# Per-group handshakes for the overflow quads, and a rebalanced start of the expert loop

A Trainium2 kernel in raw Bass, reviewed for correctness before it was run.

## The reference

~~~python
import math
import jax, jax.numpy as jnp
from jax import lax
import numpy as np
D_MODEL = 1024
BATCH = 1
SEQ = 1024
DEPTH = 1
CHUNK = 64
D_MIX = D_MODEL
D_CONV = D_MIX // 2
CONV_GROUPS = 8
CONV_WIDTH = 31
HEAD_DIM = 64
N_HEADS = (D_MIX - D_CONV) // HEAD_DIM
N_KV = 2
GROUP = N_HEADS // N_KV
WINDOW = 128
WINDOW_CHUNKS = WINDOW // CHUNK
IN_COLS = 2 * D_CONV + N_HEADS * HEAD_DIM + 2 * N_KV * HEAD_DIM
N_EXPERTS = 32
TOP_K = 4
D_FF = D_MODEL
SWIGLU_LIMIT = 7.0
SWIGLU_ALPHA = 1.702
EXPERT_BLOCK = 128
EPS = 1e-5
kernel_name = "hybrid_conformer_swa_sink_moe_block"
def rms_norm(x, g):
    xf = x.astype(jnp.float32)
    y = xf * lax.rsqrt(jnp.mean(xf * xf, axis=-1, keepdims=True) + EPS)
    return (y * g.astype(jnp.float32)).astype(x.dtype)
def layer_norm(x, g, b):
    xf = x.astype(jnp.float32)
    mu = jnp.mean(xf, axis=-1, keepdims=True)
    var = jnp.mean(jnp.square(xf - mu), axis=-1, keepdims=True)
    y = (xf - mu) * lax.rsqrt(var + EPS)
    return (y * g.astype(jnp.float32) + b.astype(jnp.float32)).astype(x.dtype)
def conformer_conv_group(a, conv_w, conv_b, ln_g, ln_b):
    val, gate = a[..., :D_CONV], a[..., D_CONV:]
    z = val * jax.nn.sigmoid(gate)
    z = lax.conv_general_dilated(
        z, conv_w[:, None, :].astype(z.dtype), window_strides=(1,),
        padding=[(CONV_WIDTH - 1, 0)],
        dimension_numbers=("NWC", "WIO", "NWC"),
        feature_group_count=D_CONV) + conv_b
    z = layer_norm(z, ln_g, ln_b)
    return jax.nn.silu(z)
def swa_sink_attention(q, k, v, q_norm_g, k_norm_g, sinks):
    B, S, _ = q.shape
    NC = S // CHUNK
    q = rms_norm(q.reshape(B, S, N_HEADS, HEAD_DIM), q_norm_g)
    k = rms_norm(k.reshape(B, S, N_KV, HEAD_DIM), k_norm_g)
    q = q.reshape(B, NC, CHUNK, N_KV, GROUP, HEAD_DIM)
    k = k.reshape(B, NC, CHUNK, N_KV, HEAD_DIM)
    v = v.reshape(B, NC, CHUNK, N_KV, HEAD_DIM)
    def band(t):
        parts = []
        for j in range(WINDOW_CHUNKS - 1, -1, -1):
            shifted = jnp.concatenate([jnp.zeros_like(t[:, :j]), t[:, :NC - j]], axis=1) if j > 0 else t
            parts.append(shifted)
        return jnp.concatenate(parts, axis=2)
    kb, vb = band(k), band(v)
    scale = 1.0 / math.sqrt(HEAD_DIM)
    s = jnp.einsum("bnqhgd,bnkhd->bnhgqk", q, kb,
                   preferred_element_type=jnp.float32) * scale
    chunk_id = jnp.arange(NC)[:, None]
    key_chunk_offset = (WINDOW_CHUNKS - 1) - jnp.arange(WINDOW)[None, :] // CHUNK
    valid = chunk_id >= key_chunk_offset
    s = jnp.where(valid[None, :, None, None, None, :], s, jnp.finfo(jnp.float32).min)
    sink = sinks.astype(jnp.float32).reshape(N_KV, GROUP)[None, None, :, :, None, None]
    m = jnp.maximum(jnp.max(s, axis=-1, keepdims=True), sink)
    e = jnp.exp(s - m)
    p = e / (jnp.sum(e, axis=-1, keepdims=True) + jnp.exp(sink - m))
    o = jnp.einsum("bnhgqk,bnkhd->bnqhgd", p.astype(vb.dtype), vb)
    return o.reshape(B, S, N_HEADS * HEAD_DIM)
def clamped_swiglu_expert(xb, w1, b1, w2, b2):
    h = xb @ w1 + b1
    x_glu = jnp.minimum(h[..., :D_FF], SWIGLU_LIMIT)
    x_lin = jnp.clip(h[..., D_FF:], -SWIGLU_LIMIT, SWIGLU_LIMIT)
    act = x_glu * jax.nn.sigmoid(SWIGLU_ALPHA * x_glu) * (x_lin + 1.0)
    return act @ w2 + b2
def moe(xf, router_w, router_b, w1, b1, w2, b2):
    T, D = xf.shape
    logits = (xf @ router_w).astype(jnp.float32) + router_b.astype(jnp.float32)
    top_val, top_idx = lax.top_k(logits, TOP_K)
    gates = jax.nn.softmax(top_val, axis=-1)
    A = T * TOP_K
    e_flat = top_idx.reshape(A)
    order = jnp.argsort(e_flat, stable=True)
    e_sorted = e_flat[order]
    counts = jnp.bincount(e_flat, length=N_EXPERTS)
    start = jnp.cumsum(counts) - counts
    padded = (counts + EXPERT_BLOCK - 1) // EXPERT_BLOCK * EXPERT_BLOCK
    pad_end = jnp.cumsum(padded)
    pad_start = pad_end - padded
    dest_sorted = pad_start[e_sorted] + (jnp.arange(A) - start[e_sorted])
    n_blocks = -(-A // EXPERT_BLOCK) + N_EXPERTS
    P = n_blocks * EXPERT_BLOCK
    slot_token = jnp.zeros((P,), jnp.int32).at[dest_sorted].set((order // TOP_K).astype(jnp.int32))
    block_expert = jnp.minimum(
        jnp.searchsorted(pad_end, jnp.arange(n_blocks) * EXPERT_BLOCK, side="right"),
        N_EXPERTS - 1)
    def run_block(args):
        tok, e = args
        return clamped_swiglu_expert(xf[tok], w1[e], b1[e], w2[e], b2[e])
    ys = lax.map(run_block, (slot_token.reshape(n_blocks, EXPERT_BLOCK), block_expert))
    ys = ys.reshape(P, D)
    dest = jnp.zeros((A,), jnp.int32).at[order].set(dest_sorted.astype(jnp.int32))
    y_assign = ys[dest].reshape(T, TOP_K, D)
    return jnp.einsum("tk,tkd->td", gates.astype(y_assign.dtype), y_assign)
def setup_inputs(seed: int = 0) -> dict:
    key = jax.random.key(seed)
    ks = jax.random.split(key, 20)
    f32 = jnp.float32
    nrm = lambda k, shape, s: jax.random.normal(k, shape, f32) * s
    return {
        "x": nrm(ks[0], (BATCH, SEQ, D_MODEL), 1.0),
        "norm1_g": 1.0 + nrm(ks[1], (D_MODEL,), 0.02),
        "w_in": nrm(ks[2], (D_MODEL, IN_COLS), D_MODEL ** -0.5),
        "conv_w": nrm(ks[3], (CONV_WIDTH, D_CONV), CONV_WIDTH ** -0.5),
        "conv_b": nrm(ks[4], (D_CONV,), 0.02),
        "conv_ln_g": 1.0 + nrm(ks[5], (D_CONV,), 0.02),
        "conv_ln_b": nrm(ks[6], (D_CONV,), 0.02),
        "q_norm_g": 1.0 + nrm(ks[7], (HEAD_DIM,), 0.02),
        "k_norm_g": 1.0 + nrm(ks[8], (HEAD_DIM,), 0.02),
        "sinks": nrm(ks[9], (N_HEADS,), 1.0),
        "w_out": nrm(ks[10], (D_MIX, D_MODEL), D_MIX ** -0.5),
        "norm2_g": 1.0 + nrm(ks[11], (D_MODEL,), 0.02),
        "router_w": nrm(ks[12], (D_MODEL, N_EXPERTS), D_MODEL ** -0.5),
        "router_b": nrm(ks[13], (N_EXPERTS,), 0.01),
        "w1": nrm(ks[14], (N_EXPERTS, D_MODEL, 2 * D_FF), D_MODEL ** -0.5),
        "b1": nrm(ks[15], (N_EXPERTS, 2 * D_FF), 0.02),
        "w2": nrm(ks[16], (N_EXPERTS, D_FF, D_MODEL), D_FF ** -0.5),
        "b2": nrm(ks[17], (N_EXPERTS, D_MODEL), 0.02),
    }
def reference(x, norm1_g, w_in, conv_w, conv_b, conv_ln_g, conv_ln_b, q_norm_g,
              k_norm_g, sinks, w_out, norm2_g, router_w, router_b, w1, b1, w2, b2):
    B, S, D = x.shape
    h = x
    for _ in range(DEPTH):
        u = rms_norm(h, norm1_g)
        proj = u @ w_in
        c0 = 2 * D_CONV
        c1 = c0 + N_HEADS * HEAD_DIM
        c2 = c1 + N_KV * HEAD_DIM
        conv_out = conformer_conv_group(proj[..., :c0], conv_w, conv_b, conv_ln_g, conv_ln_b)
        attn_out = swa_sink_attention(proj[..., c0:c1], proj[..., c1:c2], proj[..., c2:],
                                      q_norm_g, k_norm_g, sinks)
        mixed = jnp.concatenate([conv_out, attn_out], axis=-1)
        h = h + mixed @ w_out
        v = rms_norm(h, norm2_g).reshape(B * S, D)
        h = h + moe(v, router_w, router_b, w1, b1, w2, b2).reshape(B, S, D)
    return h
_drawn_inputs = setup_inputs
def setup_inputs(seed=0):
    import zlib
    import numpy as np
    out = dict(_drawn_inputs(seed))
    spreads = {}
    factors = {'q_norm_g': 6.055, 'k_norm_g': 3.577, 'sinks': 4.121, 'b1': 5.498, 'b2': 6.289}
    for name, (base, spread) in spreads.items():
        noise = np.random.default_rng([zlib.crc32(name.encode()), seed]).standard_normal(out[name].shape)
        drawn = base * np.exp(spread * noise) if base else spread * noise
        out[name] = __import__('jax').numpy.asarray(drawn.astype(out[name].dtype))
    for name, factor in factors.items():
        out[name] = (out[name] * factor).astype(out[name].dtype)
    return out
~~~

## The kernel before

This version passed the check below.

Parts that the change does not touch are left out, as marked.

~~~python
from contextlib import ExitStack
import numpy as np
import concourse.bass as bass
from concourse import mybir
P = 128
SEQ, D = 1024, 1024
NT = SEQ // P
KD = D // P
D_CONV, WIDTH = 512, 31
CT = D_CONV // P
PAD = WIDTH - 1
HD, NH, NKV = 64, 8, 2
GROUP = NH // NKV
QKV = NH * HD + 2 * NKV * HD
CHUNK = 64
WIN = 3 * CHUNK
NE, TOPK, FF = 32, 4, 1024
MT = FF // P
SLOTS = 256
WIDTHS = [128, 136, 144, 152, 176, 192, 256]
QG_ROWS = 32
QUADS = (SLOTS - P) // QG_ROWS
TQ = 64
QMAX = NE + SEQ * TOPK // SLOTS
QROW = D // 4 + NE
ROW = 4 * QROW
LIMIT, ALPHA, EPS = 7.0, 1.702, 1e-5
NEG = -1.0e30
HALF = 512
BANK_PAIRS = ((0, 2), (1, 3))
def hybrid_block(nc, x, norm1_g, w_in, conv_w, conv_b, conv_ln_g, conv_ln_b, q_norm_g, k_norm_g, sinks,
                 w_out, norm2_g, router_w, router_b, w1, b1, w2, b2, out):
    f32, bf16, i32, u32 = mybir.dt.float32, mybir.dt.bfloat16, mybir.dt.int32, mybir.dt.uint32
    ALU, ACT, AX = mybir.AluOpType, mybir.ActivationFunctionType, mybir.AxisListType
# ... lines 35 to 37 left out
    rows_d = nc.dram_tensor("token_rows", [SEQ, ROW], f32, kind="Internal").ap()
    quads_d = rows_d.rearrange("s (q c) -> (s q) c", q=4)
    out_q = out2.rearrange("s (q c) -> (s q) c", q=4)
    with ExitStack() as ctx:
        ctx.enter_context(nc.allow_non_contiguous_dma(reason="small constants"))
        def sb(name, shape, dt=f32):
            return ctx.enter_context(nc.sbuf_tensor(name, shape, dt))
        def sem(name):
            return ctx.enter_context(nc.semaphore(name))
        KW = 256
# ... lines 48 to 77 left out
        S = part(9.5, NH, WIN)
# ... lines 79 to 179 left out
        def col(c):
            return cols[:, c:c + 1]
        bank = [ctx.enter_context(nc.psum_tensor(f"bank{b}", [P, HALF], f32)) for b in range(8)]
        x_in = [sem(f"x_in{t}") for t in range(NT)]
# ... lines 184 to 204 left out
        vt_mm, vt_ev, lg_mm, lg_neg, eg_ready, gate_ready, mask_ready, lt_mm, lt_ev, fold_ready = (
            sem(n) for n in ("vt_mm", "vt_ev", "lg_mm", "lg_neg", "eg_ready", "gate_ready", "mask_ready", "lt_mm", "lt_ev",
                             "fold_ready"))
        y_ready = sem("y_ready")
        row_out = [sem(f"row_out{i}") for i in range(2)]
        h_out = [sem(f"h_out{i}") for i in range(4)]
        early_mm = sem("early_mm")
        rank_mm, diag_ready, tab_mm, tab_ready = (sem(n) for n in ("rank_mm", "diag_ready", "tab_mm", "tab_ready"))
        w1_in = [sem(f"w1_in{c}") for c in range(2)]
        w2_in = [sem(f"w2_in{c}") for c in range(2)]
        oh_ready, idx_mm, idx_ready = sem("oh_ready"), sem("idx_mm"), sem("idx_ready")
        gath_in = [sem(f"gath_in{h}") for h in range(2)]
        first_tok_ready = sem("first_tok_ready")
        quad_in, g2_in, spots_ready, spread_mm, idx_q_ready = (sem(n) for n in (
            "quad_in", "g2_in", "spots_ready", "spread_mm", "idx_q_ready"))
        xt_mm, xt_ev, cur_ready = sem("xt_mm"), sem("xt_ev"), sem("cur_ready")
        hid_mm, hid_free, g1_ready, sg_ready, sg_free, act_ready = (sem(n) for n in (
            "hid_mm", "hid_free", "g1_ready", "sg_ready", "sg_free", "act_ready"))
        yt_mm, yt_ev, yq_mm, yq_ev, yq_ready = (sem(n) for n in ("yt_mm", "yt_ev", "yq_mm", "yq_ev", "yq_ready"))
        added, quad_added, all_landed = sem("added"), sem("quad_added"), sem("all_landed")
        pool_past = sem("pool_past")
        dve_own, act_own, pool_own, dve_loop = sem("dve_own"), sem("act_own"), sem("pool_own"), sem("dve_loop")
        N_ROWS, N_SMALL = 10, 4
        ATTN = range(NT)
        EARLY, UNITS = 2, 2 * CT
        def unit_of(s):
            return EARLY + s if EARLY + s < UNITS else None
        block = ctx.enter_context(nc.Block())
        def store_rows(sp, t):
# ... lines 234 to 237 left out
        def expert(w, e):
            return w[e] if isinstance(e, int) else w[ds(e, 1), :, :].rearrange("e a b -> (e a) b")
        def load_w1(sp, c, e):
            src = expert(w1, e)
            for side in range(2):
                lo = side * FF + c * HALF
                sp.dma_start(w1_sb[:, :, lo:lo + HALF],
                             src[:, lo:lo + HALF].rearrange("(k p) n -> p k n", p=P)).then_inc(w1_in[c], 16)
        def load_w2(sp, c, e):
            src = expert(w2, e)
            sp.dma_start(w2_sb[:, :, c * HALF:(c + 1) * HALF],
                         src[:, c * HALF:(c + 1) * HALF].rearrange("(k p) n -> p k n", p=P)).then_inc(w2_in[c], 16)
        def load_b2(sp, e):
            src = b2[e:e + 1, :] if isinstance(e, int) else b2[ds(e, 1), :]
            sp.dma_start(b2_rows, src.to_broadcast([P, D])).then_inc(b2_in, 16)
            for j in range(4):
                sp.dma_start(b2_q[j * QG_ROWS:(j + 1) * QG_ROWS, :],
                             src[:, j * (D // 4):(j + 1) * (D // 4)].to_broadcast([QG_ROWS, D // 4])).then_inc(b2_in, 16)
        @block.sync
        def _(sp):
# ... lines 258 to 281 left out
            for dst, src in as_rows:
                sp.dma_start(dst, src).then_inc(rows_in, 16)
            load_x(range(4, NT))
            for dst, src in small:
                sp.dma_start(dst, src).then_inc(small_in, 16)
            load_cv(1, P, D_CONV - P)
            sp.dma_start(w_qkv, w_in[:, 2 * D_CONV:].rearrange("(k p) n -> p k n", p=P)).then_inc(wqkv_in, 16)
# ... lines 289 to 313 left out
            for h in range(2):
                sp.wait_ge(gath_in[h], 16)
            for c in range(2):
                load_w2(sp, c, 0)
            load_b2(sp, 0)
            sp.wait_ge(tab_ready, 1)
            n_pass = sp.value_load(tabI[0:1, 3 * TQ:3 * TQ + 1], min_val=NE, max_val=QMAX)
            with sp.Fori(1, n_pass) as q:
                e = sp.value_load(tabI[0:1, ds(q, 1)], min_val=0, max_val=NE - 1)
                for c in range(2):
                    sp.wait_ge(hid_mm, q * MT + (4 * c + 4 - MT))
                    load_w1(sp, c, e)
                for c in range(2):
                    sp.wait_ge(yt_mm, q * 2 + (c - 1))
                    if c == 0:
                        sp.wait_ge(yq_mm, q)
                    load_w2(sp, c, e)
                sp.wait_ge(y_ready, q)
                load_b2(sp, e)
        def turned_bank(g):
            return bank[g] if g < KD else bank[4 + g % 4]
        def mixed_bank(t):
            return 6 if t == 0 else 2 * (t % 2)
        def quad_bank(g):
            return bank[3 + 4 * (g // 2)], (g % 2) * (D // 4)
        def older_bank(s):
            return 5 if s == NT - 1 else 2
        def o_bank(s):
            return 4 if s == NT - 1 else 3
        def gather_first(pool):
            pool.wait_ge(idx_ready, 1)
            pool.sem_inc(pool_past, 1)
            for h in range(2):
                pool.indirect_dma_start(out=gath[:, h, :], out_offset=None, in_=rows_d,
                                        in_offset=bass.IndirectOffsetOnAxis(ap=idx_next[:, h:h + 1], axis=0)
                                        ).then_inc(gath_in[h], 16)
        def gather_quads(pool, groups):
            pool.sem_inc(pool_past, 1)
            for g in groups:
                pool.indirect_dma_start(out=gath_q[:, g, :], out_offset=None, in_=quads_d,
                                        in_offset=bass.IndirectOffsetOnAxis(ap=idx_q[:, g:g + 1], axis=0)
# ... lines 355 to 358 left out
        def add_quads(pool, g):
            pool.indirect_dma_start(out=out_q, out_offset=bass.IndirectOffsetOnAxis(ap=idxq_cur[:, g:g + 1], axis=0),
                                    in_=ytq[:, g, :], in_offset=None, compute_op=ALU.add
                                    ).then_inc(quad_added, 16)
        @block.gpsimd
        def _(pool):
            own = [0]
            def link(ins):
                own[0] += 1
                ins.then_inc(pool_own, 1)
                pool.wait_ge(pool_own, own[0])
            def rsqrt_mean(dst, src, n, done):
                w = src.shape[-1]
                link(pool.tensor_scalar(src, src, 1.0 / n, EPS, ALU.mult, ALU.add))
                pool.tensor_tensor(dst, src, mhalf[:, 0:w], ALU.pow).then_inc(done, 1)
            link(pool.memset(ident[:], 0.0))
            link(pool.affine_select(out=ident[:], in_=ident[:], compare_op=ALU.not_equal, fill=1.0, base=0,
# ... lines 376 to 439 left out
            pool.reg_mov(wide, 0)
            pool.wait_ge(tab_ready, 1)
            n_pass = pool.value_load(tabI[0:1, 3 * TQ:3 * TQ + 1], min_val=NE, max_val=QMAX)
            def landed(pool, q):
                pool.wait_ge(added, q * 16 + 16)
                pool.wait_ge(quad_added, pool.snap(wide, min_val=0, max_val=QMAX) * (16 * QUADS) + 16)
            with pool.Fori(0, n_pass) as q:
                over = pool.value_load(tabI[0:1, ds(q + TQ, 1)])
                landed(pool, q)
                pool.sem_inc(all_landed, 1)
                pool.wait_ge(idx_q_ready, q + 1)
                for i in range(4):
                    pool.wait_ge(hid_mm, q * 8 + 5 + i)
                    gather_quads(pool, (2 * i, 2 * i + 1))
                pool.wait_ge(yq_ready, q + 1)
                pool.sem_inc(pool_past, 1)
                with pool.If(over > 0):
                    for g in range(QUADS):
                        add_quads(pool, g)
                    pool.reg_add(wide, wide, 1)
                pool.wait_ge(y_ready, q + 1)
                pool.sem_inc(pool_past, 1)
                add_rows(pool)
            landed(pool, n_pass)
        def act_pass(a, q):
            q8 = a.snap(q * 8)
            q2 = a.snap(q * 2)
            for m in range(MT):
                a.wait_ge(g1_ready, q8 + m + 1)
                a.wait_ge(sg_free, q8 + m + 1)
                a.activation(sg[:, m % 2, :], g1[:, m % 2, :], ACT.Sigmoid, scale=ALPHA).then_inc(sg_ready, 1)
            def take_rows(b):
                a.wait_ge(yt_mm, q2 + b + 1)
                if b == 0:
                    a.wait_ge(cur_ready, q + 1)
                    a.wait_ge(all_landed, q + 1)
                lo = b * HALF
                a.activation(ytok[:, lo:lo + HALF], bank[4 + b][:], ACT.Copy, scale=gate_cur[:, 0:1]).then_inc(yt_ev, 1)
            def take_quads():
                a.wait_ge(yq_mm, q + 1)
                for g in range(QUADS):
                    src, at = quad_bank(g)
                    last = a.activation(ytq[:, g, :], src[:, at:at + D // 4], ACT.Copy, scale=gq_cur[:, g:g + 1])
                last.then_inc(yq_ev, 1)
            take_rows(0)
            take_quads()
            take_rows(1)
        @block.scalar
        def _(a):
            own = [0]
            def link(ins):
                own[0] += 1
                ins.then_inc(act_own, 1)
                a.wait_ge(act_own, own[0])
            a.dma_start(rows30[0:8, :], norm1_g.rearrange("(r c) -> r c", r=8)).then_inc(g1_in, 16)
            def square_x(t):
# ... lines 496 to 499 left out
            def take_uT(g):
                h, k = divmod(g, KD)
                a.wait_ge(ut_mm, g + 1)
                a.activation(uT[:, k, h * HALF:(h + 1) * HALF], turned_bank(g)[:], ACT.Copy, scale=col(G1 + k)
                             ).then_inc(ut_act, 1)
            for t in range(4):
# ... lines 506 to 511 left out
            for g in range(KD, 2 * KD, 2):
                take_uT(g)
            def take_gate(i, src):
                if i >= 2:
                    a.wait_ge(z_ready, i - 1)
                a.activation(sigb[:, i % 2, :], src[:], ACT.Sigmoid).then_inc(glu_ev, 1)
            def take_val(i, src):
                a.activation(valb[:, i % 2, :], src[:], ACT.Copy).then_inc(glu_ev, 1)
            def tap_zero(i):
                c, h = divmod(i, 2)
                a.wait_ge(z_ready, i + 1)
                a.activation(cT[:, c, h * HALF:(h + 1) * HALF], zT[:, c, h * HALF:(h + 1) * HALF], ACT.Identity,
                             scale=col(CW + c * WIDTH), bias=col(CB + c)).then_inc(first_tap, 1)
            a.wait_ge(cols_done, 1)
            for i in range(EARLY):
# ... lines 527 to 534 left out
            def take_kv(s):
# ... lines 536 to 539 left out
                a.activation(sq[:, HALF:HALF + P], bank[5][:, 0:P], ACT.Square)
                a.activation(vv[:, s, :], bank[5][:, P:2 * P], ACT.Copy).then_inc(kv_ev, 1)
            def take_qT(s):
                a.wait_ge(qt_mm, s + 1)
# ... lines 544 to 546 left out
            def take_scores(s):
# ... lines 548 to 552 left out
                for n, b in enumerate(BANK_PAIRS[0] + BANK_PAIRS[1]):
# ... lines 554 to 557 left out
                    a.activation(S[CHUNK:P, 2 * b:2 * b + 2, CHUNK:], src[CHUNK:P, :, CHUNK:], ACT.Copy,
                                 scale=HD ** -0.5).then_inc(s_ev, 1)
            def exps(s):
                a.wait_ge(m_ready, s + 1)
# ... lines 562 to 574 left out
            def take_PT(s):
                for g in range(NKV):
                    a.wait_ge(pt_mm, 3 * s + g + 1)
                    a.activation(PTc[:, g * GROUP:(g + 1) * GROUP, :],
                                 bank[g][:].rearrange("p (j q) -> p j q", j=GROUP), ACT.Copy).then_inc(pt_ev, 1)
                a.wait_ge(pt_mm, 3 * s + 3)
                a.activation(PTp, bank[older_bank(s)][:].rearrange("p (j q) -> p j q", j=NH), ACT.Copy
# ... lines 582 to 592 left out
            def swish(h):
                for c in range(CT):
                    a.wait_ge(cn_done, CT * h + c + 1)
                    src = cT[:, c, h * HALF:(h + 1) * HALF]
                    a.activation(src, src, ACT.Silu, bias=col(LB + c), scale=col(LG + c)).then_inc(mix_ready, 1)
            take_kv(0)
            take_q(0)
# ... lines 600 to 638 left out
            def take_vT(t, sides=(0, 1)):
                if t >= 1:
                    a.wait_ge(lt_mm, t)
                for b in sides:
                    a.wait_ge(vt_mm, 2 * t + b + 1)
                    a.activation(vT[:, 4 * b:4 * b + 4, :], bank[4 + b][:].rearrange("p (k q) -> p k q", k=4),
                                 ACT.Copy).then_inc(vt_ev, 1)
            def take_lT(t):
                a.wait_ge(lt_mm, t + 1)
                a.activation(lgT[:], bank[6][:, 0:P], ACT.Copy).then_inc(lt_ev, 1)
            def gate_exp(t):
                a.wait_ge(lg_neg, t + 1)
# ... lines 651 to 660 left out
                    normalize(NT - 1)
                    take_PT(NT - 1)
                    swish(1)
                if 1 <= t < NT - 1:
                    gate_exp(t - 1)
            take_vT(NT - 1, (0,))
            gate_exp(NT - 2)
            h_square(NT - 1)
            take_lT(NT - 1)
            gate_exp(NT - 1)
            for i in range(2):
                a.wait_ge(h_out[i], 16 * (NT // 4))
            for h in range(2):
                a.wait_ge(gath_in[h], 16)
                for b in range(2):
                    a.activation(first_tok[:, h, b * HALF:(b + 1) * HALF].rearrange("p (k q r) -> p q k r", k=4, q=4),
                                 gath[:, h, :].rearrange("p (q c) -> p q c", q=4)[:, :, b * P:(b + 1) * P]
                                 .rearrange("p q (k r) -> p q k r", k=4), ACT.Copy).then_inc(first_tok_ready, 1)
                for b in range(2):
                    a.wait_ge(xt_mm, 2 * h + b + 1)
                    a.activation(xT[:, 4 * b:4 * b + 4, h * P:(h + 1) * P],
                                 bank[6 - 2 * h + b][:].rearrange("p (k s) -> p k s", k=4), ACT.Copy).then_inc(xt_ev, 1)
            a.sem_inc(yq_ev, 1)
            a.wait_ge(tab_ready, 1)
            n_pass = a.value_load(tabI[0:1, 3 * TQ:3 * TQ + 1], min_val=NE, max_val=QMAX)
            with a.Fori(0, n_pass) as q:
                act_pass(a, q)
        OWN = 32
        FIRST_Q = SLOTS + 8
        def take_codes(v):
            return v.tensor_copy(idf[:], bank[2][:, SLOTS:SLOTS + 4])
        def take_idx(v, dst):
            codes = idf[:].rearrange("p (h c) -> p c h", c=2)
            return v.scalar_tensor_tensor(dst, codes[:, 0], float(P), codes[:, 1], ALU.mult, ALU.add)
        def dve_pass(v, q, e, e_next, prep, one_hots):
            q8 = v.snap(q * 8)
            q32 = v.snap(q * OWN)
            own = [0]
            def link(ins):
# ... lines 700 to 724 left out
            for m in range(1, MT):
# ... lines 726 to 730 left out
                if m == 2:
                    v.wait_ge(idx_mm, q + 2)
                    link(take_codes(v))
                    link(take_idx(v, idxf[:]))
                    v.tensor_copy(idxq_pass[:], idx_q[:, QUADS:])
                    link(v.tensor_copy(idx_pass[:], idx_next[:]))
                    v.tensor_copy(idx_next[:], idxf[:]).then_inc(idx_ready, 1)
                    v.tensor_tensor(spots[:], idxf[:].unsqueeze(2).to_broadcast([P, 2, 4]),
                                    quad[:].unsqueeze(1).to_broadcast([P, 2, 4]), ALU.mult).then_inc(spots_ready, 1)
                if m == 3:
                    v.wait_ge(spread_mm, q + 2)
                    v.tensor_scalar(idx_q[:], bank[6][:, 16:24], 4.0, quad_id[:], ALU.mult, ALU.add
                                    ).then_inc(idx_q_ready, 1)
                if m == 4:
                    v.wait_ge(all_landed, q + 1)
                    v.tensor_copy(idx_cur[:], idx_pass[:, 0:1])
                    v.tensor_copy(idxq_cur[:], idxq_pass[:])
                    v.tensor_copy(gq_cur[:], gq_pass[:])
                    link(v.tensor_copy(gate_cur[:], gate_pass[:]))
                    v.sem_inc(cur_ready, 1)
            hidden_b(MT - 1)
            v.wait_ge(quad_in, q * 128 + 128)
# ... lines 753 to 756 left out
                    ins.then_inc(xt_ev, 1)
            next_gates = gath_q[:, :, ds(e_next + D // 4, 1)].rearrange("p g o -> p (g o)")
            v.tensor_copy(gq_pass[:], next_gates[:, QUADS:])
            link(v.tensor_tensor(gsel[:], next_gates[:, 0:QUADS], quad[:], ALU.mult))
            link(v.tensor_reduce(gate_pass[:], gsel[:], AX.X, ALU.add))
            v.sem_inc(dve_loop, OWN - own[0])
            v.wait_ge(b2_in, q * 80 + 80)
            def add_b2(b):
                v.wait_ge(yt_ev, q * 2 + b + 1)
                y = ytok[:, b * HALF:(b + 1) * HALF]
                return v.scalar_tensor_tensor(y, b2_rows[:, b * HALF:(b + 1) * HALF], gate_cur[:, 0:1], y, ALU.mult, ALU.add)
            add_b2(0)
            v.wait_ge(yq_ev, q + 2)
            for g in range(QUADS):
                last = v.scalar_tensor_tensor(ytq[:, g, :], b2_q, gq_cur[:, g:g + 1], ytq[:, g, :], ALU.mult, ALU.add)
            last.then_inc(yq_ready, 1)
            add_b2(1).then_inc(y_ready, 1)
        @block.vector
        def _(v):
            own = [0]
            def link(ins):
                own[0] += 1
                ins.then_inc(dve_own, 1)
                v.wait_ge(dve_own, own[0])
            v.wait_ge(g1_mm, 1)
            v.tensor_copy(cols[:, G1:G1 + KD], bank[7][:, 0:KD]).then_inc(g1_done, 1)
            def norm_x(t):
                v.wait_ge(xrs, t + 1)
# ... lines 785 to 797 left out
            v.tensor_copy(copies[:].rearrange("p (q e) -> p q e", q=4), fold[:].unsqueeze(1).to_broadcast([P, 4, NE])
                          ).then_inc(fold_ready, 1)
            link(v.tensor_reduce(quad[:], ident[:].rearrange("p (g e) -> p g e", g=4), AX.X, ALU.add))
            link(v.scalar_tensor_tensor(quad_id[:], quad[:, 2:3], 2.0, quad[:, 1:2], ALU.mult, ALU.add))
            link(v.scalar_tensor_tensor(quad_id[:], quad[:, 3:4], 3.0, quad_id[:], ALU.mult, ALU.add))
            for t in range(4, NT):
                norm_x(t)
# ... lines 805 to 823 left out
            SPLIT = 16
# ... lines 825 to 910 left out
            def residual(t, sides=(0, 1)):
# ... lines 912 to 914 left out
                for b in sides:
                    v.wait_ge(wo_mm, 2 * t + b + 1)
                    v.tensor_tensor(hb[:, t % 4, b * HALF:(b + 1) * HALF], bank[mixed_bank(t) + b][:],
                                    xh[:, t % 2, b * HALF:(b + 1) * HALF], ALU.add).then_inc(h_ready if b else h_half, 1)
            def norm_v(t):
                v.wait_ge(h_rs, t + 1)
# ... lines 921 to 993 left out
            take_idx(v, idx_next[:]).then_inc(idx_ready, 1)
            take_idx(v, idxf[:])
            ROUNDS = P // NE
            left, tier, circ, keys, hits = (cand[:, i, :] for i in range(5))
            EXPERT, BASE, OWN_KEY, OWN_CIRC, AT, RUN, WRAP, TIER, PACK = range(9)
            def t1(c):
                return tc[:, c:c + 1]
            link(v.tensor_tensor(left.rearrange("p (j e) -> p j e", j=ROUNDS), nE[:].unsqueeze(1).to_broadcast([P, ROUNDS, NE]),
                                 given[:].rearrange("p (j e) -> p j e", j=ROUNDS), ALU.subtract))
# ... lines 1003 to 1005 left out
            link(v.tensor_tensor(hits, left, least[:], ALU.is_le))
            link(v.scalar_tensor_tensor(tier, hits, float(TQ), tier, ALU.mult, ALU.add))
            v.tensor_reduce(dead[:], hits, AX.X, ALU.add)
            link(v.tensor_scalar(circ, tier, tier[:, 0:1], None, ALU.subtract))
# ... lines 1010 to 1016 left out
            link(v.tensor_scalar(hits, keys, t1(OWN_KEY), None, ALU.is_lt))
            link(v.tensor_reduce(t1(AT), hits, AX.X, ALU.add))
            link(v.tensor_scalar(hits, circ, t1(OWN_CIRC), None, ALU.is_equal))
            v.tensor_reduce(t1(RUN), hits, AX.X, ALU.add)
            link(v.tensor_tensor(t1(WRAP), t1(OWN_CIRC), tier[:, 0:1], ALU.add))
            link(v.scalar_tensor_tensor(t1(PACK), t1(WRAP), float(P), t1(RUN), ALU.mult, ALU.add))
            link(v.tensor_scalar(t1(TIER), t1(WRAP), float(len(WIDTHS)), -float(len(WIDTHS)), ALU.is_ge, ALU.mult))
            link(v.tensor_tensor(t1(TIER), t1(TIER), t1(WRAP), ALU.add))
            link(v.tensor_scalar(place[:], iota_c[:, 0:TQ], t1(AT), None, ALU.is_equal))
            for i, c in enumerate((EXPERT, TIER, PACK, BASE)):
                last = v.tensor_scalar(diag[:, i * TQ:(i + 1) * TQ], place[:], t1(c), None, ALU.mult)
            last.then_inc(diag_ready, 1)
            v.wait_ge(tab_mm, 1)
            v.tensor_copy(tabI[:, 0:3 * TQ], bank[1][:, 0:3 * TQ])
            v.tensor_copy(baseB[:], bank[1][:, 3 * TQ:4 * TQ])
            v.tensor_scalar(tabI[:, 3 * TQ + 1:3 * TQ + 2], wraps[:], 0.0, 1.0, ALU.is_gt, ALU.add)
            v.tensor_scalar(tabI[:, 3 * TQ:3 * TQ + 1], dead[:], -1.0, float(P), ALU.mult, ALU.add).then_inc(tab_ready, 1)
            for h in range(2):
                v.wait_ge(gath_in[h], 16)
            v.tensor_copy(gate_pass[:], gath[:, 0, D // 4:D // 4 + 1])
            v.tensor_scalar(spots[:, 0, :], quad[:], idxf[:, 1:2], None, ALU.mult)
            v.tensor_scalar(spots[:, 1, :], quad[:], gath[:, 1, D // 4:D // 4 + 1], None, ALU.mult).then_inc(spots_ready, 1)
            v.sem_inc(hid_free, 2)
            v.sem_inc(sg_free, 2)
            v.wait_ge(spread_mm, 1)
            v.tensor_scalar(idx_q[:, QUADS:], bank[2][:, FIRST_Q:FIRST_Q + QUADS], 4.0, quad_id[:], ALU.mult, ALU.add)
            link(v.tensor_copy(gq_pass[:], bank[2][:, FIRST_Q + QUADS:FIRST_Q + 2 * QUADS]))
            for i in range(4):
                v.wait_ge(h_out[i], 16 * (NT // 4))
            v.wait_ge(tab_ready, 1)
            n_pass = v.value_load(tabI[0:1, 3 * TQ:3 * TQ + 1], min_val=NE, max_val=QMAX)
            with v.Fori(0, n_pass) as q:
                e = v.value_load(tabI[0:1, ds(q, 1)])
                e_next = v.value_load(tabI[0:1, ds(q + 1, 1)])
                dve_pass(v, q, e, e_next, prep, one_hots)
        def pe_pass(pe, q, n, halves, slots_to_tokens):
            mm = pe.matmul
            q2, q8 = pe.snap(q * 2), pe.snap(q * 8)
            q4, q4_low = pe.snap(q * 4 + 4), pe.snap(q * 4 + 2)
            q16, q32 = pe.snap(q * 16 + 16), pe.snap(q * 32 + 32)
            for m in range(MT):
                if m % 4 == 0:
                    pe.wait_ge(w1_in[m // 4], q32)
                pe.wait_ge(hid_free, q8 + m + 1)
                for side in range(2):
                    lo = side * FF + m * P
                    for k in range(KD):
                        if m == 0 and side == 0 and k == 0:
                            pe.wait_ge(xt_ev, q4 if n > P else q4_low)
                        last = mm(bank[m % 2][:, side * SLOTS:side * SLOTS + n],
                                  w1_sb[:, k, lo:lo + P], xT[:, k, 0:n],
# ... lines 1068 to 1071 left out
                if m == 3:
                    pe.wait_ge(spots_ready, q + 2)
                    mm(bank[6][:, 16:24], copies[:], spots[:].rearrange("p h g -> p (h g)"), start=True,
                       stop=True).then_inc(spread_mm, 1)
            def down_rows(b):
                pe.wait_ge(w2_in[b], q16)
                pe.wait_ge(yt_ev, q2)
                for m in range(MT):
                    if b == 0:
                        pe.wait_ge(act_ready, q8 + m + 1)
                    last = mm(bank[4 + b][:], act[:, m, 0:P], w2_sb[:, m, b * HALF:(b + 1) * HALF],
                              start=m == 0, stop=m == MT - 1)
                last.then_inc(yt_mm, 1)
            def down_quads(groups):
                pe.wait_ge(w2_in[1], q16)
                pe.wait_ge(yq_ev, q + 1)
                for g in range(groups):
                    dst, at = quad_bank(g)
                    lo = P + g * QG_ROWS
                    for m in range(MT):
                        for j in range(4):
                            last = mm(dst[j * QG_ROWS:(j + 1) * QG_ROWS, at:at + D // 4], act[:, m, lo:lo + QG_ROWS],
                                      w2_sb[:, m, j * (D // 4):(j + 1) * (D // 4)], start=m == 0, stop=m == MT - 1)
                last.then_inc(yq_mm, 1)
            down_rows(0)
            if n == P:
                pe.sem_inc(yq_mm, 1)
            else:
                down_quads(-(-(n - P) // QG_ROWS))
            down_rows(1)
        @block.tensor
        def _(pe):
            mm = pe.matmul
            pe.wait_ge(ident_ready, 1)
            pe.wait_ge(g1_in, 16)
            pe.transpose(bank[7][:, 0:KD], rows30[0:KD, :], ident[0:KD, 0:KD]).then_inc(g1_mm, 1)
            def trans_first():
                for t in range(4):
                    pe.wait_ge(u_ready, t + 1)
# ... lines 1111 to 1124 left out
            def turn_b1():
# ... lines 1126 to 1128 left out
                last.then_inc(b1_mm, 1)
            def trans_u(groups):
                for g in groups:
                    h, k = divmod(g, KD)
                    if k == 0:
                        pe.wait_ge(u_ready, 4 * (h + 1))
                    pe.wait_ge(ut_act if g % 2 == 0 else ut_dve, g // 2 - 1)
                    for t in range(4):
                        last = pe.transpose(turned_bank(g)[:, t * P:(t + 1) * P], xin[:, 4 * h + t, k * P:(k + 1) * P],
                                            ident[:])
                    last.then_inc(ut_mm, 1)
            def gated(i, side, dst, ks=range(KD), turned=None):
                c, h = divmod(i, 2)
                lo = side * D_CONV + c * P
                for k in ks:
                    if turned is not None:
                        pe.wait_ge(ut_act if k % 2 == 0 else ut_dve, turned * (KD // 2) + k // 2 + 1)
                    last = mm(dst[:], w_cv[:, k, lo:lo + P], uT[:, k, h * HALF:(h + 1) * HALF],
                              start=k == 0, stop=k == KD - 1)
# ... lines 1148 to 1263 left out
            def mean_sum(h, lo, hi):
                if lo == 0:
                    pe.wait_ge(kv_ev, NT)
                    pe.wait_ge(consts, 1)
                    if h == 1:
                        pe.wait_ge(cen_done, CT)
                pe.wait_ge(conv_done, 2 if h == 1 and hi == CT else 1)
                for c in range(lo, hi):
                    last = mm(bank[5][:], ones_ln[:], cT[:, c, h * HALF:(h + 1) * HALF], start=c == 0, stop=c == CT - 1)
# ... lines 1273 to 1328 left out
            pe.wait_ge(fold_ready, 1)
            def keep_busy(n):
                for _ in range(n):
                    mm(bank[3][:, 0:SLOTS], ident[:], b1T[:, 0:SLOTS], start=True, stop=True)
# ... lines 1333 to 1341 left out
            def turn_rows(u, sides=(0, 1)):
# ... lines 1343 to 1346 left out
                for b in sides:
                    if u >= 1:
                        pe.wait_ge(vt_ev, 2 * u)
                    if u == 0 and b == 1:
                        pe.wait_ge(pt_ev, 3 * NT)
                    pe.wait_ge(h_ready if b else h_half, u + 1)
                    for k in range(4):
                        c = 4 * b + k
# ... lines 1355 to 1365 left out
            for t in range(NT - 1):
# ... lines 1367 to 1379 left out
                if t == 0:
# ... lines 1381 to 1385 left out
                    out_half(1, 0, (1,), range(2, CT))
                else:
                    logits(t - 1)
                if t == 1:
# ... lines 1390 to 1404 left out
            logits(NT - 1)
            keep_busy(1)
            fold_logits(NT - 1)
            keep_busy(3)
            pe.wait_ge(mask_ready, NT)
            rank_terms(NT - 1, range(NT)).then_inc(rank_mm, 1)
            rank_terms(NT, range(NT), bank[1]).then_inc(rank_mm, 1)
            keep_busy(2)
            def slots_to_tokens(n, halves=2):
                pe.wait_ge(oh_ready, n)
                for h in range(halves):
                    for t in range(NT):
                        last = mm(bank[2][:, SLOTS + 2 * h:SLOTS + 2 * h + 2], onehot[:, t, h * P:(h + 1) * P], tokcode[:, t, :],
                                  start=t == 0, stop=t == NT - 1)
                last.then_inc(idx_mm, 1)
            slots_to_tokens(1)
            keep_busy(11)
            def first_x(h):
                if h == 1:
                    pe.wait_ge(vt_ev, 2 * NT)
                for k in range(KD):
                    if k % 4 == 0:
                        pe.wait_ge(first_tok_ready, 2 * h + k // 4 + 1)
                    last = pe.transpose(bank[6 - 2 * h + k // 4][:, (k % 4) * P:(k % 4 + 1) * P],
                                        first_tok[:, h, k * P:(k + 1) * P], ident[:])
                    if k % 4 == 3:
                        last.then_inc(xt_mm, 1)
            first_x(0)
            keep_busy(1)
            pe.wait_ge(diag_ready, 1)
            mm(bank[1][:, 0:4 * TQ], ones_f[:], diag[:], start=True, stop=True).then_inc(tab_mm, 1)
            keep_busy(1)
            first_x(1)
            pe.wait_ge(tab_ready, 1)
            n_laps = pe.value_load(tabI[0:1, 3 * TQ + 1:3 * TQ + 2], min_val=1, max_val=2)
            pe.wait_ge(spots_ready, 1)
            mm(bank[2][:, FIRST_Q:FIRST_Q + 2 * QUADS], copies[:], spots[:].rearrange("p h g -> p (h g)"), start=True,
               stop=True).then_inc(spread_mm, 1)
            done = pe.alloc_register("passes_done")
            pe.reg_mov(done, 0)
            with pe.Fori(0, n_laps) as lap:
                lap_base = pe.snap(lap * (len(WIDTHS) * P))
                def passes(begin, end, n, halves):
                    with pe.Fori(begin, end):
                        q = pe.snap(done, min_val=0, max_val=QMAX - 1)
                        pe_pass(pe, q, n, halves, slots_to_tokens)
                        pe.reg_add(done, done, 1)
                for i, n in enumerate(WIDTHS):
                    first = pe.snap(done, min_val=0, max_val=QMAX)
                    entry = pe.value_load(tabI[0:1, ds(first + 2 * TQ, 1)])
                    entry = pe.snap(entry - lap_base)
                    with pe.If(entry < (i + 1) * P):
                        length = pe.snap(entry - i * P, min_val=1, max_val=QMAX)
                        if n > P:
                            passes(0, length, n, 2)
                        else:
                            with pe.If(length > 1):
                                passes(1, length, n, 1)
                            passes(0, 1, n, 2)
_INS = ["x", "norm1_g", "w_in", "conv_w", "conv_b", "conv_ln_g", "conv_ln_b", "q_norm_g", "k_norm_g", "sinks",
        "w_out", "norm2_g", "router_w", "router_b", "w1", "b1", "w2", "b2"]
def kernel(**inputs):
# ... lines 1467 to 1470 left out
    for name in _INS:
        a = np.ascontiguousarray(inputs[name])
        arrays[f"in_{name}"] = a
        args.append(nc.dram_tensor(f"in_{name}", a.shape, mybir.dt.from_np(a.dtype), kind="ExternalInput").ap())
    out = nc.dram_tensor("out", (1, SEQ, D), mybir.dt.float32, kind="ExternalOutput").ap()
    hybrid_block(nc, *args, out)
    r = run_bass_kernel_spmd(nc, [arrays], core_ids=[0])
    return r.results[0]["out"]
~~~

## The change

The overflow path of each expert pass used to be handed over as one block. It is now pipelined by group: PE, ACT, DVE and Pool exchange `yq_mm`, `yq_ev` and `yq_ready` once per group of 32 slots, and consecutive groups alternate between banks 3 and 7 so that evacuation overlaps the next group's matmuls. Before the loop, DVE takes over the second half of the first token rearrangement from ACT. The table work is reordered so that `tab_ready` and the spread matmul come sooner.

~~~diff
--- before.py
+++ after.py
@@ -213,9 +213,9 @@
         w1_in = [sem(f"w1_in{c}") for c in range(2)]
         w2_in = [sem(f"w2_in{c}") for c in range(2)]
         oh_ready, idx_mm, idx_ready = sem("oh_ready"), sem("idx_mm"), sem("idx_ready")
         gath_in = [sem(f"gath_in{h}") for h in range(2)]
-        first_tok_ready = sem("first_tok_ready")
+        first_tok_ready, first_rest = sem("first_tok_ready"), sem("first_rest")
         quad_in, g2_in, spots_ready, spread_mm, idx_q_ready = (sem(n) for n in (
             "quad_in", "g2_in", "spots_ready", "spread_mm", "idx_q_ready"))
         xt_mm, xt_ev, cur_ready = sem("xt_mm"), sem("xt_ev"), sem("cur_ready")
         hid_mm, hid_free, g1_ready, sg_ready, sg_free, act_ready = (sem(n) for n in (
@@ -325,18 +325,23 @@
                     load_w1(sp, c, e)
                 for c in range(2):
                     sp.wait_ge(yt_mm, q * 2 + (c - 1))
                     if c == 0:
-                        sp.wait_ge(yq_mm, q)
+                        sp.wait_ge(yq_mm, q * QUADS)
                     load_w2(sp, c, e)
                 sp.wait_ge(y_ready, q)
                 load_b2(sp, e)
         def turned_bank(g):
             return bank[g] if g < KD else bank[4 + g % 4]
         def mixed_bank(t):
             return 6 if t == 0 else 2 * (t % 2)
+        def first_rows_of(h, b):
+            return first_tok[:, h, b * HALF:(b + 1) * HALF].rearrange("p (k q r) -> p q k r", k=4, q=4)
+        def gathered_of(h, b):
+            return (gath[:, h, :].rearrange("p (q c) -> p q c", q=4)[:, :, b * P:(b + 1) * P]
+                    .rearrange("p q (k r) -> p q k r", k=4))
         def quad_bank(g):
-            return bank[3 + 4 * (g // 2)], (g % 2) * (D // 4)
+            return bank[3 + 4 * (g % 2)], (g // 2) * (D // 4)
         def older_bank(s):
             return 5 if s == NT - 1 else 2
         def o_bank(s):
             return 4 if s == NT - 1 else 3
@@ -450,12 +455,13 @@
                 pool.wait_ge(idx_q_ready, q + 1)
                 for i in range(4):
                     pool.wait_ge(hid_mm, q * 8 + 5 + i)
                     gather_quads(pool, (2 * i, 2 * i + 1))
-                pool.wait_ge(yq_ready, q + 1)
-                pool.sem_inc(pool_past, 1)
+                q_quads = pool.snap(q * QUADS)
                 with pool.If(over > 0):
                     for g in range(QUADS):
+                        pool.wait_ge(yq_ready, q_quads + g + 1)
+                        pool.sem_inc(pool_past, 1)
                         add_quads(pool, g)
                     pool.reg_add(wide, wide, 1)
                 pool.wait_ge(y_ready, q + 1)
                 pool.sem_inc(pool_past, 1)
@@ -475,13 +481,13 @@
                     a.wait_ge(all_landed, q + 1)
                 lo = b * HALF
                 a.activation(ytok[:, lo:lo + HALF], bank[4 + b][:], ACT.Copy, scale=gate_cur[:, 0:1]).then_inc(yt_ev, 1)
             def take_quads():
-                a.wait_ge(yq_mm, q + 1)
+                q_quads = a.snap(q * QUADS)
                 for g in range(QUADS):
+                    a.wait_ge(yq_mm, q_quads + g + 1)
                     src, at = quad_bank(g)
-                    last = a.activation(ytq[:, g, :], src[:, at:at + D // 4], ACT.Copy, scale=gq_cur[:, g:g + 1])
-                last.then_inc(yq_ev, 1)
+                    a.activation(ytq[:, g, :], src[:, at:at + D // 4], ACT.Copy, scale=gq_cur[:, g:g + 1]).then_inc(yq_ev, 1)
             take_rows(0)
             take_quads()
             take_rows(1)
         @block.scalar
@@ -669,19 +675,17 @@
             take_lT(NT - 1)
             gate_exp(NT - 1)
             for i in range(2):
                 a.wait_ge(h_out[i], 16 * (NT // 4))
+            a.wait_ge(gath_in[0], 16)
+            for b in range(2):
+                a.activation(first_rows_of(0, b), gathered_of(0, b), ACT.Copy).then_inc(first_tok_ready, 1)
             for h in range(2):
-                a.wait_ge(gath_in[h], 16)
-                for b in range(2):
-                    a.activation(first_tok[:, h, b * HALF:(b + 1) * HALF].rearrange("p (k q r) -> p q k r", k=4, q=4),
-                                 gath[:, h, :].rearrange("p (q c) -> p q c", q=4)[:, :, b * P:(b + 1) * P]
-                                 .rearrange("p q (k r) -> p q k r", k=4), ACT.Copy).then_inc(first_tok_ready, 1)
                 for b in range(2):
                     a.wait_ge(xt_mm, 2 * h + b + 1)
                     a.activation(xT[:, 4 * b:4 * b + 4, h * P:(h + 1) * P],
                                  bank[6 - 2 * h + b][:].rearrange("p (k s) -> p k s", k=4), ACT.Copy).then_inc(xt_ev, 1)
-            a.sem_inc(yq_ev, 1)
+            a.sem_inc(yq_ev, QUADS)
             a.wait_ge(tab_ready, 1)
             n_pass = a.value_load(tabI[0:1, 3 * TQ:3 * TQ + 1], min_val=NE, max_val=QMAX)
             with a.Fori(0, n_pass) as q:
                 act_pass(a, q)
@@ -765,12 +769,13 @@
                 v.wait_ge(yt_ev, q * 2 + b + 1)
                 y = ytok[:, b * HALF:(b + 1) * HALF]
                 return v.scalar_tensor_tensor(y, b2_rows[:, b * HALF:(b + 1) * HALF], gate_cur[:, 0:1], y, ALU.mult, ALU.add)
             add_b2(0)
-            v.wait_ge(yq_ev, q + 2)
+            q_quads = v.snap(q * QUADS + QUADS)
             for g in range(QUADS):
-                last = v.scalar_tensor_tensor(ytq[:, g, :], b2_q, gq_cur[:, g:g + 1], ytq[:, g, :], ALU.mult, ALU.add)
-            last.then_inc(yq_ready, 1)
+                v.wait_ge(yq_ev, q_quads + g + 1)
+                v.scalar_tensor_tensor(ytq[:, g, :], b2_q, gq_cur[:, g:g + 1], ytq[:, g, :], ALU.mult, ALU.add
+                                       ).then_inc(yq_ready, 1)
             add_b2(1).then_inc(y_ready, 1)
         @block.vector
         def _(v):
             own = [0]
@@ -1025,18 +1030,20 @@
             link(v.tensor_scalar(place[:], iota_c[:, 0:TQ], t1(AT), None, ALU.is_equal))
             for i, c in enumerate((EXPERT, TIER, PACK, BASE)):
                 last = v.tensor_scalar(diag[:, i * TQ:(i + 1) * TQ], place[:], t1(c), None, ALU.mult)
             last.then_inc(diag_ready, 1)
+            v.wait_ge(gath_in[1], 16)
+            v.wait_ge(gath_in[0], 16)
+            v.tensor_scalar(spots[:, 0, :], quad[:], idxf[:, 1:2], None, ALU.mult)
+            v.tensor_scalar(spots[:, 1, :], quad[:], gath[:, 1, D // 4:D // 4 + 1], None, ALU.mult).then_inc(spots_ready, 1)
+            for b in range(2):
+                v.tensor_copy(first_rows_of(1, b), gathered_of(1, b)).then_inc(first_rest, 1)
             v.wait_ge(tab_mm, 1)
             v.tensor_copy(tabI[:, 0:3 * TQ], bank[1][:, 0:3 * TQ])
-            v.tensor_copy(baseB[:], bank[1][:, 3 * TQ:4 * TQ])
             v.tensor_scalar(tabI[:, 3 * TQ + 1:3 * TQ + 2], wraps[:], 0.0, 1.0, ALU.is_gt, ALU.add)
             v.tensor_scalar(tabI[:, 3 * TQ:3 * TQ + 1], dead[:], -1.0, float(P), ALU.mult, ALU.add).then_inc(tab_ready, 1)
-            for h in range(2):
-                v.wait_ge(gath_in[h], 16)
+            v.tensor_copy(baseB[:], bank[1][:, 3 * TQ:4 * TQ])
             v.tensor_copy(gate_pass[:], gath[:, 0, D // 4:D // 4 + 1])
-            v.tensor_scalar(spots[:, 0, :], quad[:], idxf[:, 1:2], None, ALU.mult)
-            v.tensor_scalar(spots[:, 1, :], quad[:], gath[:, 1, D // 4:D // 4 + 1], None, ALU.mult).then_inc(spots_ready, 1)
             v.sem_inc(hid_free, 2)
             v.sem_inc(sg_free, 2)
             v.wait_ge(spread_mm, 1)
             v.tensor_scalar(idx_q[:, QUADS:], bank[2][:, FIRST_Q:FIRST_Q + QUADS], 4.0, quad_id[:], ALU.mult, ALU.add)
@@ -1083,20 +1090,22 @@
                               start=m == 0, stop=m == MT - 1)
                 last.then_inc(yt_mm, 1)
             def down_quads(groups):
                 pe.wait_ge(w2_in[1], q16)
-                pe.wait_ge(yq_ev, q + 1)
+                pe.wait_ge(yq_ev, q * QUADS + QUADS)
                 for g in range(groups):
+                    if g >= 2:
+                        pe.wait_ge(yq_ev, q * QUADS + (QUADS + g - 1))
                     dst, at = quad_bank(g)
                     lo = P + g * QG_ROWS
                     for m in range(MT):
                         for j in range(4):
                             last = mm(dst[j * QG_ROWS:(j + 1) * QG_ROWS, at:at + D // 4], act[:, m, lo:lo + QG_ROWS],
                                       w2_sb[:, m, j * (D // 4):(j + 1) * (D // 4)], start=m == 0, stop=m == MT - 1)
-                last.then_inc(yq_mm, 1)
+                    last.then_inc(yq_mm, 1 if g < groups - 1 else QUADS - groups + 1)
             down_rows(0)
             if n == P:
-                pe.sem_inc(yq_mm, 1)
+                pe.sem_inc(yq_mm, QUADS)
             else:
                 down_quads(-(-(n - P) // QG_ROWS))
             down_rows(1)
         @block.tensor
@@ -1417,30 +1426,28 @@
                         last = mm(bank[2][:, SLOTS + 2 * h:SLOTS + 2 * h + 2], onehot[:, t, h * P:(h + 1) * P], tokcode[:, t, :],
                                   start=t == 0, stop=t == NT - 1)
                 last.then_inc(idx_mm, 1)
             slots_to_tokens(1)
-            keep_busy(11)
+            keep_busy(15)
             def first_x(h):
                 if h == 1:
                     pe.wait_ge(vt_ev, 2 * NT)
                 for k in range(KD):
                     if k % 4 == 0:
-                        pe.wait_ge(first_tok_ready, 2 * h + k // 4 + 1)
+                        pe.wait_ge(first_rest if h else first_tok_ready, k // 4 + 1)
                     last = pe.transpose(bank[6 - 2 * h + k // 4][:, (k % 4) * P:(k % 4 + 1) * P],
                                         first_tok[:, h, k * P:(k + 1) * P], ident[:])
                     if k % 4 == 3:
                         last.then_inc(xt_mm, 1)
             first_x(0)
-            keep_busy(1)
             pe.wait_ge(diag_ready, 1)
             mm(bank[1][:, 0:4 * TQ], ones_f[:], diag[:], start=True, stop=True).then_inc(tab_mm, 1)
-            keep_busy(1)
             first_x(1)
-            pe.wait_ge(tab_ready, 1)
-            n_laps = pe.value_load(tabI[0:1, 3 * TQ + 1:3 * TQ + 2], min_val=1, max_val=2)
             pe.wait_ge(spots_ready, 1)
             mm(bank[2][:, FIRST_Q:FIRST_Q + 2 * QUADS], copies[:], spots[:].rearrange("p h g -> p (h g)"), start=True,
                stop=True).then_inc(spread_mm, 1)
+            pe.wait_ge(tab_ready, 1)
+            n_laps = pe.value_load(tabI[0:1, 3 * TQ + 1:3 * TQ + 2], min_val=1, max_val=2)
             done = pe.alloc_register("passes_done")
             pe.reg_mov(done, 0)
             with pe.Fori(0, n_laps) as lap:
                 lap_base = pe.snap(lap * (len(WIDTHS) * P))
~~~

## The check

The check is the build for the chip, then a run in the instruction-level simulator with its race detector on. The run must end, and the outputs must be finite and agree with the reference within bounds. The ways it can end:

A. it passes
B. a data race: two accesses to the same memory (SBUF, PSUM or DRAM) that nothing orders, a PSUM bank conflict among them
C. a semaphore race: a wait that different increments can meet, or an increment or clear that is not ordered with a wait and can change what the wait sees
D. deadlock or hang: instructions wait on each other for ever, whether the build finds the cycle, the simulator stops, or the run times out
E. NaN or inf turns up in an output or on the way
F. wrong values: finite, but they differ from the reference by more than the check allows
G. a read of memory that was never written or still holds another tile's data, or an access out of bounds
H. the build refuses the kernel: no space, an operand or instruction that the hardware rules do not allow, or a check of the builder such as low-precision accumulation
I. the chip stops the program with an error

## The review, before the run

QUADS is (256-128)/32 = 4.

**Counts of the quad semaphores.**
- `yq_mm`: `down_quads` gives 1 per group and `QUADS - groups + 1` on the last. That is 4 for one group, 1+3 for two, and 1+1+1+1 for four. The `n == P` branch adds 4. Every pass totals 4, matching ACT's `q_quads + g + 1` and SP's `q * QUADS`.
- `yq_ev`: it is seeded with 4 and gains 4 per pass. PE's `q * QUADS + QUADS` means all earlier passes were read. DVE's `q*4 + 4 + g + 1` matches.
- `yq_ready`: 4 per pass. Pool skips these waits when `over` is 0, but `y_ready` is incremented later on DVE, so nothing slips.

**Banks 3 and 7.** Groups 0 and 2 use bank 3; groups 1 and 3 use bank 7. Before g=2, PE waits for `yq_ev` 4q+5, when group 0 has been read. Before g=3 it waits for 4q+6, when group 1 has been read. A `start` therefore never meets ACT in one bank. With few groups ACT reads stale quarters, but they are the same four quarters as before.

**ytq.** ACT overwrites it only after `all_landed`. Within a pass, `yq_ev` orders DVE after ACT on each `g` slice, and `yq_ready` orders the add DMA after DVE. No cycle among the groups: PE g=2 waits on ACT g=0, whose own `yq_mm` wait needs only PE g=0.

**Start-up order.** PE runs `first_x(0)`, the table matmul, then `first_x(1)`. DVE raises `diag_ready`, writes `spots`, raises `first_rest`, and only then waits for `tab_mm`. No deadlock. The two rearranged views have equal shapes (4, 4, 32). `spots_ready` covers both spots writes, since DVE completes in order.

**Bank 1, the least trusted place.** Previously `v.tensor_copy(baseB[:], bank[1][:, 3 * TQ:4 * TQ])` came before the instruction carrying `tab_ready`. PE's wait on `tab_ready` thus proved that DVE had finished with bank 1. The copy now comes after that instruction.

PE next writes bank 1 in pass 0 at m=1, through `mm(bank[m % 2]...)`. Its waits there are:
- `tab_ready`, raised before the copy;
- `w1_in` from SP and `xt_ev` from ACT, neither of which follows the copy;
- `hid_free >= 2`, satisfied by `v.sem_inc(hid_free, 2)`.

That `sem_inc` is a bare sequencer increment with no `link` in front of it. The Trainium skill's PSUM page says such an increment can fire while earlier engine work is in flight, so it is no completion signal. The code uses the safe form elsewhere, with `link(...)` before `v.sem_inc(cur_ready, 1)`. The later `link` on `gq_pass` protects DVE's own use of `baseB`, but no visible PE wait before m=1 follows it.

With n=128 the write covers columns 0–127 and 256–383, while the read covers 192–255. The bytes do not overlap. The bank and partitions are the same, which is a bank conflict that nothing orders. In real time m=0's 16 matmuls probably hide it, so the outcome depends on the detector judging order by bank.

**first_tok on DVE, second suspicion.** ACT waits for `h_out[0]` and `h_out[1]` before writing `first_tok` and `xT`, which suggests that one of them shares memory with `hb`. DVE now writes `first_tok[:, 1]` after only `gath_in`, and its own `h_out` waits come later. If `first_tok` is the overlay, the store of `hb` slot 1 may race too. The layout is not shown.

**Smaller risks.** `then_inc(yq_mm, 3)` or 4 on a matmul is unusual, but `sem_inc` with 2 already builds. Numerics are unchanged.

Chances: A 38, B 48, C 3, D 3, E 1, F 2, G 1, H 3, I 1.

Forecast: B

## The result

The version failed with a data race.

~~~text
PsumBankConflict: PSUM bank conflict (core 0): PE WRITE(bank1) and the earlier DVE READ(bank1) both use PSUM bank 1, partitions 0-31, and nothing orders them: the earlier instruction is DVE instruction #577 and engine PE is only synchronized with DVE instructions through #576. Two engines may not access one 2048-byte PSUM bank within the same 32-partition quadrant at the same time, reads included and whether or not their bytes overlap (here partitions 0-127 on DVE and 0-127 on PE): the bank is one single-ported RAM per partition and the hardware does not arbitrate. On trn2 the NEFF runs to completion and NRT reports TRAINIUM_NC_ERROR_TYPE_PSUM_COLLISION (NRT_EXEC_COMPLETED_WITH_ERR, code 1004), a colliding read can return corrupted data and a colliding Activation or DVE write is mostly dropped; measured for every pairing of a PE write, an Activation read or write and a DVE read or write in one block, clean across quadrants and across banks. Order the two with a semaphore wait, or put them on different banks. (neuron-cc's scheduler fences such pairs, in a pass concourse does not run; Tile serializes the accesses to each PSUM bank.)
Prior Instruction I-2658 : DVE TensorCopy out=[dt.float32@baseB_set:[[64, 128], [1, 64]]] in=[dt.float32@bank1_set+192:[[512, 128], [1, 64]]] 
Current Instruction I-4322 :  PE Matmult wait:S[hid_free]>=R[PE_tmp_4319] out=[dt.float32@bank1_set:[[512, 128], [1, 128]]] in=[dt.float32@arena_set+24576:[[47296, 128], [1, 128]], dt.float32@arena_set+128:[[47296, 128], [1, 128]]] start_tensor_calc=True stop_tensor_calc=False tile_size=(128, 128) tile_position=(0, 0) 
~~~

## The repair

A later version passed the same check. Against the failing version:

~~~diff
--- before.py
+++ after.py
@@ -1033,21 +1033,21 @@
             last.then_inc(diag_ready, 1)
             v.wait_ge(gath_in[1], 16)
             v.wait_ge(gath_in[0], 16)
             v.tensor_scalar(spots[:, 0, :], quad[:], idxf[:, 1:2], None, ALU.mult)
             v.tensor_scalar(spots[:, 1, :], quad[:], gath[:, 1, D // 4:D // 4 + 1], None, ALU.mult).then_inc(spots_ready, 1)
             for b in range(2):
                 v.tensor_copy(first_rows_of(1, b), gathered_of(1, b)).then_inc(first_rest, 1)
             v.wait_ge(tab_mm, 1)
             v.tensor_copy(tabI[:, 0:3 * TQ], bank[1][:, 0:3 * TQ])
+            v.tensor_copy(baseB[:], bank[1][:, 3 * TQ:4 * TQ])
             v.tensor_scalar(tabI[:, 3 * TQ + 1:3 * TQ + 2], wraps[:], 0.0, 1.0, ALU.is_gt, ALU.add)
             v.tensor_scalar(tabI[:, 3 * TQ:3 * TQ + 1], dead[:], -1.0, float(P), ALU.mult, ALU.add).then_inc(tab_ready, 1)
-            v.tensor_copy(baseB[:], bank[1][:, 3 * TQ:4 * TQ])
             v.tensor_copy(gate_pass[:], gath[:, 0, D // 4:D // 4 + 1])
             v.sem_inc(hid_free, 2)
             v.sem_inc(sg_free, 2)
             v.wait_ge(spread_mm, 1)
             v.tensor_scalar(idx_q[:, QUADS:], bank[2][:, FIRST_Q:FIRST_Q + QUADS], 4.0, quad_id[:], ALU.mult, ALU.add)
             link(v.tensor_copy(gq_pass[:], bank[2][:, FIRST_Q + QUADS:FIRST_Q + 2 * QUADS]))
             for i in range(4):
                 v.wait_ge(h_out[i], 16 * (NT // 4))
             v.wait_ge(tab_ready, 1)
~~~

## Why

**The cause.** The passing version reads bank 1 twice on DVE and then raises the semaphore:

- `v.tensor_copy(tabI[:, 0:3 * TQ], bank[1][:, 0:3 * TQ])`
- `v.tensor_copy(baseB[:], bank[1][:, 3 * TQ:4 * TQ])`
- two `v.tensor_scalar` on `tabI`, the second ending in `.then_inc(tab_ready, 1)`

PE executes `pe.wait_ge(tab_ready, 1)` before its pass loop. That wait therefore also told PE that DVE had finished reading bank 1, although its stated purpose is the `value_load` of `n_laps`.

The change moved the `baseB` copy to just after the instruction that carries `tab_ready`. The wait now covers every DVE instruction up to that one and no further. This matches the message: the earlier access is DVE instruction #577, with `bank1_set+192` (3 * TQ = 192) as input and `baseB_set` as output. PE "is only synchronized with DVE instructions through #576", which fits the `tab_ready` carrier immediately before the copy.

**How PE gets there.** In `pe_pass` the hidden products go to `bank[m % 2]`, so the first write to bank 1 after the tables comes at m=1 of the first pass executed (q = 0). It waits for `hid_free` to reach q8 + m + 1 = 2. That value comes from `v.sem_inc(hid_free, 2)`, a bare increment with no `link` before it, and the checker does not take it as proof that #577 has ended.

The other waits before that matmul also leave the copy out. `tab_ready` precedes it, and `spots_ready` is raised earlier in DVE's order. The `xt_ev` counts that the first pass waits for are raised by ACT, on a path that takes nothing from DVE after the copy. The w1 load for the first pass is in lines left out, but the tool found no ordering through it either.

The reported matmul fits: it waits on `hid_free`, has `start_tensor_calc=True`, and writes 128 columns from the start of bank 1. The bytes do not meet the copy's columns 192–255. The rule is per bank and 32-partition quadrant, so disjoint columns do not help.

**The repair.** It moves one line, the `baseB` copy, back above the two `tabI` scalars. `tab_ready` is then raised by a DVE instruction that follows both reads of bank 1, and PE's existing wait orders every PE write to bank 1 that comes after it. This is a real ordering on a completion increment, not a silencing of the checker. Its price is that `tab_ready` waits for one more small copy; the effect on time is not shown.

Everything else in the change stays in the repaired version and passes there: the per-group `yq_mm`, `yq_ev` and `yq_ready` counts, the new `quad_bank` mapping, `first_rest` with DVE's rearrangement, and the earlier spread matmul. None of these caused this failure.

A `link` around the moved copy before `v.sem_inc(hid_free, 2)` should also order the two; not run.

**Not settled.** The message does not say whether the two accesses would have overlapped in real time. The consumer of `baseB` is not among the printed lines.

## On a chip

It could do harm: the Trainium skill's PSUM page says a PE write and a DVE read in one bank and quadrant at the same time collide even at disjoint columns, that the run then ends with status 1004, and that the colliding read mostly returns wrong data. By the code, the 16 matmuls of m=0 lie between PE's `tab_ready` wait and the write, so the 64-column copy may usually finish first. No chip run is shown, and nothing but timing keeps the two apart.

## The review in hindsight

The review was right in both letter and place. The deciding step was to ask what `tab_ready` had proved to PE before the move, and then to list PE's waits before m=1 one by one. Seeing that `v.sem_inc(hid_free, 2)` has no `link` in front of it closed the last way out. The tool named the same copy, the same bank and the same `hid_free` wait.

One flaw is real: "the outcome depends on the detector judging order by bank" left open what the list under The check states: outcome B is two accesses that nothing orders, a PSUM bank conflict among them. The review had already applied the PSUM page's rule that a different address in the same bank and quadrant still collides. With both put together, B deserved a clearer lead than 48 against 38 for A.

The second suspicion, a race on `first_tok` if it overlays `hb`, did not come true. The repaired version keeps DVE's early write to `first_tok` and passes. Whether the two share memory is not shown; the layout is in lines left out.

## What to carry to other kernels

When an instruction is moved past the one that carries a `then_inc`, list everything the wait on that semaphore had been protecting, including buffers and PSUM banks it was not named for. For a PSUM read, find the next access, read or write, to any part of that bank in the same 32-partition quadrant on every other engine, and check that something orders it after the read, such as a wait on an increment attached to the read or to a later compute instruction of the same engine. Disjoint columns do not count, and a bare `sem_inc` does not prove that earlier engine work has finished.
